# A change to a kernel

A Trainium2 kernel in raw Bass. Each change is traced through the code before it is run; then its result is given, and at the end why.

## The inputs

From the reference program:

~~~python
D_MODEL = 1024
BATCH = 1
SEQ = 512
DEPTH = 1
EPS = 1e-6
CONV_WIDTH = 4
N_BRANCHES = 3
GMLP_WIDTH = D_MODEL
GMLP_GROUPS = 8
GMLP_GROUP_DIM = GMLP_WIDTH // GMLP_GROUPS
GMLP_CHUNK = 128
LRU_WIDTH = D_MODEL
LRU_HEADS = 8
LRU_HEAD_DIM = LRU_WIDTH // LRU_HEADS
LRU_C = 8.0
SSD_WIDTH = D_MODEL
SSD_HEAD_DIM = 64
SSD_HEADS = SSD_WIDTH // SSD_HEAD_DIM
SSD_GROUPS = 4
SSD_HEADS_PER_GROUP = SSD_HEADS // SSD_GROUPS
SSD_STATE = 128
SSD_CHUNK = 128
SSD_CONV_DIM = SSD_WIDTH + 2 * SSD_GROUPS * SSD_STATE
MLP_HIDDEN = 4 * D_MODEL
GMLP_IN = 2 * GMLP_WIDTH
LRU_IN = 2 * LRU_WIDTH
SSD_IN = SSD_WIDTH + SSD_CONV_DIM + SSD_HEADS
GATE_IN = N_BRANCHES * D_MODEL
D_IN = GMLP_IN + LRU_IN + SSD_IN + GATE_IN
SPLIT_POINTS = (GMLP_IN,
                GMLP_IN + LRU_IN,
                GMLP_IN + LRU_IN + SSD_WIDTH,
                GMLP_IN + LRU_IN + SSD_WIDTH + SSD_CONV_DIM,
                GMLP_IN + LRU_IN + SSD_IN)
DEPTH_2 = 2
MEM_LEN = 256
D_FF = 2816
def setup_inputs(seed=0):
    out = dict(first_inputs(seed))
    for name, value in second_inputs(seed + 1).items():
        if name != "x":
            out[name + "_2"] = value
    return out
def setup_inputs(seed=0):
    import zlib
    import numpy as np
    out = dict(_drawn_inputs(seed))
    spreads = {}
    factors = {'lru_b_r': 5.982,
     'lru_b_i': 3.912,
     'ffn1_norm_2': 5.429,
     'mix_norm_2': 3.491,
     'conf_dw_b_2': 6.214,
     'conf_ln_g_2': 36.245,
     'conf_ln_b_2': 36.623,
     'xa_norm_2': 8.0,
     'mem_norm_2': 8.0,
     'ffn2_norm_2': 8.0,
     'final_norm_2': 32.283}
    for name, (base, spread) in spreads.items():
        noise = np.random.default_rng([zlib.crc32(name.encode()), seed]).standard_normal(out[name].shape)
        drawn = base * np.exp(spread * noise) if base else spread * noise
        out[name] = __import__('jax').numpy.asarray(drawn.astype(out[name].dtype))
    for name, factor in factors.items():
        out[name] = (out[name] * factor).astype(out[name].dtype)
    return out
~~~

## The kernel

This version passes the check below. Parts that the changes do not touch are left out, as marked.

~~~python
from contextlib import ExitStack
import numpy as np
import concourse.bass as bass
from concourse import mybir
P = 128
S = 512
D = 1024
KT = D // P
NB = S // P
MEM = 256
EPS = 1e-6
LN_EPS_2 = 1e-5
# ... lines 13 to 15 left out
HEADS2, IDXH = 8, 4
# ... lines 17 to 27 left out
BATCHES = [
# ... lines 29 to 33 left out
    [("ffn1_norm_2", 16), ("mix_norm_2", 16), ("xa_norm_2", 16), ("mem_norm_2", 16), ("ffn2_norm_2", 16)],
# ... lines 35 to 37 left out
for _b, _items in enumerate(BATCHES):
# ... lines 39 to 48 left out
for _l in range(2):
    for _i, _n in enumerate(FFN_PARTS):
        PHASES += [(f"f1u{_l}{_i}", _n, 8), (f"f1d{_l}{_i}", 4, _n)]
    PHASES += [(f"kidx{_l}", 1, 8), (f"qidx{_l}", 1, 8), (f"conv{_l}", 5, 8), (f"q{_l}", 2, 8), (f"k{_l}", 2, 8), (f"vv{_l}", 2, 8),
               (f"xk{_l}", 4, 8), (f"xv{_l}", 4, 8),
               (f"mwo{_l}", 4, 8), (f"xq{_l}", 4, 8), (f"xo{_l}", 4, 8)]
    for _i, _n in enumerate(FFN_PARTS):
        PHASES += [(f"f2u{_l}{_i}", _n, 8), (f"f2d{_l}{_i}", 4, _n)]
P0, NPAIR, KTS = {}, {}, {}
_at = 0
for _name, _n, _k in PHASES:
    P0[_name], NPAIR[_name], KTS[_name] = _at, _n, _k
# ... lines 61 to 65 left out
BY_TOKEN = [P0[f"{_n}{_l}"] + _i for _n in ("vv", "xv") for _l in range(2) for _i in range(NPAIR[f"{_n}{_l}"])]
# ... lines 67 to 109 left out
        self.sem, self.name, self.n = sem, name, 0
    def mark(self, *key):
        self.n += 1
        Signal.marks[self.name, key] = self.n
        return 1
    def at(self, *key):
        return Signal.marks.get((self.name, key), 1)
# ... lines 117 to 122 left out
def cut(t, i, n=S):
    if isinstance(i, int):
        return t[:, i * n:(i + 1) * n]
    return t[:, bass.ds(i * n, n)]
def build_program(nc, A, out):
    names = [n for n, _, _ in PHASES]
    last_pair = TOTAL - 1
    with ExitStack() as ctx:
# ... lines 131 to 157 left out
        arena_at = (nc.sbuf_base + 31) // 32 * 32
        arena = sb("arena", [P, size])
        mix_shape = [P, KT // 2, 4, HALF]
        key_shape = [P, KT, INDEX]
        key_hi = nc.alloc_sbuf_tensor_at("key_hi", key_shape, F32R, offset=arena_at + 14 * S * 4)
        key_lo = nc.alloc_sbuf_tensor_at("key_lo", key_shape, F32R, offset=arena_at + (14 * S + KT * INDEX) * 4)
# ... lines 164 to 169 stand in the diff
        def tmp(i, n=S):
            return temps[:, i * S:i * S + n]
        def at(off, *shape):
            n = int(np.prod(shape))
            assert off + n <= size, (off, shape, size)
            v = arena[:, off:off + n]
            if len(shape) == 1:
                return v
            dims = "abcd"[:len(shape)]
            return v.rearrange(f"p ({' '.join(dims)}) -> p {' '.join(dims)}", **dict(zip(dims[:-1], shape[:-1])))
# ... lines 180 to 187 left out
        s_mm, s_free = sem("s_panels_multiplied"), sem("s_pairs_evacuated")
# ... lines 189 to 194 left out
        full = signal("s_bank_full")
# ... lines 196 to 209 left out
        values_a, values_v = signal("s_memory_values_hi"), signal("s_memory_values_lo")
        xa_v, xa_a = signal("s_cross_vector"), signal("s_cross_act")
# ... lines 212 to 219 left out
        T = S
# ... lines 221 to 255 left out
        memn = arena[:, 0:8 * MEM]
# ... lines 257 to 281 left out
        mem_rstd = at(20 * T, MEM)
        xq = arena[:, 6 * T:14 * T]
        xk = arena[:, 14 * T:18 * T]
        xv = at(22 * T, 2, D)
        xp = [at(26 * T + i * MEM, MEM) for i in range(2)]
        xv_flat = arena[:, 22 * T:26 * T]
        def source(name, i):
            nk = KTS[name]
            l = int(name[-1]) if name[-1].isdigit() else 0
            def columns(W, c0, r0=0):
                v = W[r0:r0 + nk * P, bass.ds(c0, 256)].rearrange("(k p) n -> p k n", p=P)
                hk = nk // 2
                return [((slice(0, hk), slice(0, 256)), v[:, 0:hk, :]), ((slice(hk, nk), slice(0, 256)), v[:, hk:nk, :])]
            def two(W1, c1, W2, c2):
                return [((slice(0, 8), slice(0, P)), W1[:, bass.ds(c1, P)].rearrange("(k p) n -> p k n", p=P)),
                        ((slice(0, 8), slice(P, 256)), W2[:, bass.ds(c2, P)].rearrange("(k p) n -> p k n", p=P))]
# ... lines 298 to 310 left out
            if name == "dt":
                v = w_in[:, F_DT:F_DT + 16].rearrange("(k p) n -> p k n", p=P)
                return [((slice(a, a + 4), slice(0, 16)), v[:, a:a + 4, :]) for a in (0, 4)]
# ... lines 314 to 327 left out
            if n == "kidx":
                v = w2[:, 3072:3136].rearrange("(k p) n -> p k n", p=P)
                w = w2[:, 3136:3140].rearrange("(k p) n -> p k n", p=P)
                return [((slice(0, 8), slice(0, 64)), v), ((slice(0, 8), slice(64, INDEX)), w)]
# ... lines 332 to 334 left out
            W, c0 = {"mwo": ("w_out_2", 0), "xk": ("xa_wkv_2", 0), "xv": ("xa_wkv_2", D), "xq": ("xa_wq_2", 0),
                     "xo": ("xa_wo_2", 0)}[n]
# ... lines 337 to 339 left out
        steps = [(b, hh) for b in range(NB) for hh in range(HEADS2)]
# ... lines 341 to 352 left out
        last_selection = {i: n for n, i in enumerate((1, 5, 7, 9, 11, 13, 15, 17, 19), 7)}
# ... lines 354 to 373 left out
        adds = {x: a for a, x in enumerate(x for x in products if x[1])}
# ... lines 375 to 377 left out
        def side_of(name):
# ... lines 379 to 383 left out
            return 1 - int(name[-1]) if name[:-1] in ("xk", "xv", "mwo", "xq", "xo") else 0
        def normed_for(name):
            return (y_hi, y_lo) if side_of(name) else (xn_hi, xn_lo)
        def inner_of(name):
            return (xn_hi, xn_lo) if side_of(name) else (y_hi, y_lo)
        def norm_buffers(r):
            return (y_hi, y_lo) if 6 <= r <= 10 else (xn_hi, xn_lo)
        def rope_tile(key):
            kind_, t = key
# ... lines 393 to 398 stand in the diff
            return G[2 * (P0[f"xk{l}"] % 2) + k]
        def query_finished(i):
            return divmod((i + 3) // 2 + 2, 2) if -2 <= i <= 8 and i % 2 == 0 else None
        def att_p(s):
# ... lines 403 to 405 left out
        def kv_panel(l, p):
            name, i, k = ("xk", "xv")[p // 8] + str(l), p % 8 // 2, p % 2
# ... lines 408 to 455 left out
        def ssd_pe(pe, take, turn, panel_of_gb):
# ... lines 457 to 463 left out
            for g in range(4):
# ... lines 465 to 471 left out
                for c in range(NB):
                    cs = slice(c * P, (c + 1) * P)
# ... lines 474 to 484 left out
                for r in range(4):
# ... lines 486 to 491 left out
                    for c in range(NB):
                        cs = slice(c * P, (c + 1) * P)
                        m = pe.matmul(o[:, cs], xdt[:, c, 64 * r:64 * r + 64], head_m[r % 2][:, cs], start=True, stop=True)
                    m.then_inc(full.sem, full.mark("y", g, r))
                    if r % 2:
# ... lines 497 to 500 left out
                        for c in range(1, NB):
                            cs = slice(c * P, (c + 1) * P)
                            m = pe.matmul(carried[:, cs], st[:, c - 1, P * (r // 2):P * (r // 2) + P], ct[:, cs], start=True, stop=True)
                        m.then_inc(full.sem, full.mark("carried", g, r // 2))
        def dsa_pe(pe, l, take, turn, half_kv, rotate, part_of_mixed):
            other = 4 + 2 * (1 - P0[f"xk{l}"] % 2)
            score_in, turned_in, sums_in, out_in = (2, 3, other + 1), (other,), (0,), ((1,), (0,))
            def scores(s):
                b, hh = steps[s]
                w = (b + 1) * P
                if b == 0:
                    pe.wait_ge(rope_v.sem, rope_v.at("tile", l, "k", hh // 2))
                pair_banks = [take(("s", l, s + x), (dsa_v, ("s", l, s + x)), score_in) for x in range(2)]
                for x in range(2):
                    o = 64 * x
                    pe.matmul(pair_banks[x][:, 0:w], cut(qkv, hh // 2)[o:o + 64, b * P:(b + 1) * P],
                              cut(qkv, 4 + hh // 2)[o:o + 64, 0:w], start=True, stop=True)\
                      .then_inc(full.sem, full.mark("s", l, s + x))
# ... lines 519 to 526 left out
            for i in range(-3, len(steps)):
                if i == -1:
                    pe.wait_ge(s_free, P0[f"vv{l}"] + 2)
                if i % 2 and i + 3 < len(steps):
                    scores(i + 3)
# ... lines 532 to 559 left out
                part_of_mixed(l, k, (4, 5, 6, 7))
        def cross_pe(pe, l, take, turn, half_query, part_of_output):
            score_in, turned_in = (2, 3), (0, 1)
            first_other = 4 + 2 * (1 - P0[f"xo{l}"] % 2)
# ... lines 564 to 582 stand in the diff
                    part_of_output(l, 1, (2, 3))
                if i in head_at:
                    x = head_at[i]
                    pe.wait_ge(values_v.sem, values_v.at(l, 3))
                    pe.wait_ge(xa_v.sem, xa_v.at("pt", l, NB * x + NB - 1))
                    for d in range(2):
                        bank = take(("xo", l, x, d), (xa_v, ("lo", l, 2 * x + d)), out_in)
                        for t in range(2):
                            w = slice(t * D + (2 * x + d) * P, t * D + (2 * x + d + 1) * P)
                            for o, (a, low) in enumerate(((xv_hi, 0), (xv_hi, 1), (xv_lo, 0))):
                                m = pe.matmul(bank[:, :], a[:, w], xpt[:, x % 2, low, t, :], start=t == 0 and o == 0,
                                              stop=t == 1 and o == 2)
                        m.then_inc(full.sem, full.mark("xo", l, x, d))
                if i == 9:
                    scores(i + 3)
                if 0 <= i + 1 < len(cross_steps):
# ... lines 599 to 604 stand in the diff
        banks = {}
        @block.tensor
        def _(pe):
            banks.update(next=0, count=4, until=[None] * 8)
            def wide(on_):
                banks["count"] = 8 if on_ else 4
                if not on_:
                    for b in range(4, 8):
                        if banks["until"][b] is not None:
                            s_, k_ = banks["until"][b]
                            pe.wait_ge(s_.sem, s_.at(*k_))
                        banks["until"][b] = None
            def take(key, until, among=None):
# ... lines 618 to 623 left out
                if banks["until"][b] is not None:
                    s_, k_ = banks["until"][b]
                    pe.wait_ge(s_.sem, s_.at(*k_))
# ... lines 627 to 629 left out
            def sum_parts(bank, what):
                for t, part in enumerate(parts_of_sum(what)):
                    m = pe.matmul(bank[:, :], ones_r[:, :], part, start=t == 0, stop=t == 1)
                return m
            def turn(key, blocks, until, among=None):
                bank, m = take(key, until, among), None
                for o, src in enumerate(blocks):
# ... lines 637 to 639 left out
            def panel(k, bank, hi, lo, tiles, n, ready=None):
                m = None
                for kt in tiles:
                    if ready:
                        ready(k, kt)
                    for t, (a, b) in enumerate(((w_hi, hi), (w_hi, lo), (w_lo, hi))):
# ... lines 646 to 650 left out
            def pair(name, i, n, q, first, second, width, ready=None, after=None):
                if not isinstance(n, int) or n >= 2:
                    pe.wait_ge(s_free, n - 1)
                for k, (hi, lo) in enumerate((first, second)):
# ... lines 655 to 665 left out
            def blocks(name):
                nk, (hi, lo) = KTS[name], inner_of(name)
                late = (P0[name] - 1) % 2
                def product(i, m, bank, tiles, start):
                    j, ins = 7 * i + m, None
                    w_h, w_l = slot(w_hi, j, nk), slot(w_lo, j, nk)
                    for p in tiles:
# ... lines 673 to 683 left out
                        for t, (a, b) in enumerate(((w_h, b_h), (w_h, b_l), (w_l, b_h))):
# ... lines 685 to 753 left out
            for kt in range(KT):
                pe.wait_ge(norm_v.sem, norm_v.at("lo", 0, kt))
                for t, (a, b) in enumerate(((w_hi, n_hi), (w_hi, n_lo), (w_lo, n_hi))):
# ... lines 757 to 851 left out
            def half_query(l, x):
                i, k, n = x // 4, x % 4 // 2, P0[f"xq{l}"] + x // 4
                if x % 2 == 0:
# ... lines 855 to 858 left out
                    elif k == 0:
                        pe.wait_ge(xa_v.sem, xa_v.at("q", l, i - 1))
# ... lines 861 to 889 left out
            def part_of_output(l, k, tiles):
                n = P0[f"xo{l}"]
                if tiles[0] == 0:
                    if k == 0:
                        pe.wait_ge(xa_v.sem, xa_v.at("q", l, 3))
# ... lines 895 to 898 left out
                for kt in tiles:
                    pe.wait_ge(xa_v.sem, xa_v.at("lo", l, kt))
# ... lines 901 to 966 left out
            def values(l):
                hi, lo = normed_for(f"vv{l}")
                for i in range(2):
                    n = P0[f"vv{l}"] + i
                    pe.wait_ge(s_free, n - 1)
                    for k in range(2):
                        pe.wait_ge(s_wlo, 2 * n + k + 1)
                        for b in range(NB):
                            bank = G[2 * (n % 2) + b // 2][:, 256 * (b % 2):256 * (b % 2) + 256]
                            for kt in range(4 * k, 4 * k + 4):
                                x = slice(kt * S + b * P, kt * S + (b + 1) * P)
                                w = slice(kt % 4 * 256, kt % 4 * 256 + 256)
                                for t, (a, c) in enumerate(((hi, w_hi), (hi, w_lo), (lo, w_hi))):
# ... lines 980 to 1006 left out
            for l in range(2):
                def ffn(f, r):
                    for part in range(3):
# ... lines 1010 to 1016 left out
                        gemm(f"{f}d{l}{part}", inner_of(f"{f}d{l}{part}"), ready=y_ready(BASE[f"{f}d{l}{part}"][2], FFN_PARTS[part]),
# ... lines 1018 to 1026 left out
                for kt in range(KT):
                    pe.wait_ge(norm_v.sem, norm_v.at("lo", r + 1, kt))
                    for t, (a, b) in enumerate(((key_hi, hi), (key_hi, lo), (key_lo, hi))):
# ... lines 1030 to 1038 left out
                for i in range(1, 4):
                    n = P0[f"mwo{l}"] + i
                    pair(f"mwo{l}", i, n, n % 2, inner_of(f"mwo{l}"), inner_of(f"mwo{l}"), S)
# ... lines 1042 to 1045 left out
                pe.wait_ge(s_free, P0[f"xq{l}"])
                cross_pe(pe, l, take, turn, half_query, part_of_output)
                wide(False)
                for i in range(1, 4):
                    n = P0[f"xo{l}"] + i
                    pair(f"xo{l}", i, n, n % 2, inner_of(f"xo{l}"), inner_of(f"xo{l}"), S)
# ... lines 1052 to 1064 left out
        def ssd_act(act, link, after_panel_of_gb):
            for g in range(4):
# ... lines 1067 to 1071 left out
                def exponentials(r):
# ... lines 1073 to 1078 left out
                    part = slice(64 * (r % 2), 64 * (r % 2) + 64)
# ... lines 1080 to 1111 left out
        def mem_hi(act, l, j):
            act.activation(cut(normed_for(f"xk{l}")[0], j)[:, 0:MEM], cut(memn, j, MEM), ACT.Copy, scale=col("mem_norm_2", 8 * l + j))\
               .then_inc(norm_a.sem, norm_a.mark("mem_hi", l, j))
        def dsa_act(act, l, prep, product):
            mixed_, _ = inner_of(f"mwo{l}")
            def kv_out(p):
                name, i, k, n = kv_panel(l, p)
                if name[1] == "v":
                    if i == 0:
                        act.wait_ge(conv_a.sem, conv_a.at("product", l, *products[-1]))
                    act.activation(xv[:, :, i * 256:(i + 1) * 256], kv_bank(l, i % 2)[:, :].rearrange("p (t f) -> p t f", t=2),
                                   ACT.Copy).then_inc(s_free, 1)
                    return
                ins = act.activation(cut(xk, 2 * i + k, MEM), kv_bank(l, k)[:, 0:MEM], ACT.Copy)
# ... lines 1126 to 1181 left out
            return y_[:, 4 * S:8 * S].rearrange("p (t q) -> p t q", t=4)[:, :, b * P:(b + 1) * P]
        def out_bank(l, b):
            return B[BANK.get(("ot", l, b), 0)][:, :].rearrange("p (t q) -> p t q", t=4)
        def out_hi(act, l, b):
# ... lines 1186 to 1191 stand in the diff
                    act.wait_ge(xa_v.sem, xa_v.at("inverse", l, s))
                    act.activation(xp[s % 2], xp[s % 2], ACT.Copy, scale=small[:, 156 + s % 2:157 + s % 2])\
                       .then_inc(xa_a.sem, xa_a.mark("p", l, s))
                s = i + 2
                if s < len(cross_steps):
                    act.wait_ge(xa_v.sem, xa_v.at("neg", l, s))
                    if s >= 2:
                        act.wait_ge(full.sem, full.at("xp", l, s - 2))
                    act.activation(xp[s % 2], B[BANK.get(("xs", l, s), 0)][:, 0:MEM], ACT.Exp, scale=1.0 / 16.0,
                                   bias=small[:, 152 + s % 2:153 + s % 2],
                                   accum_out=small[:, 154 + s % 2:155 + s % 2]).then_inc(xa_a.sem, xa_a.mark("exp", l, s))
                if query_finished(i):
# ... lines 1204 to 1209 stand in the diff
                    act.wait_ge(full.sem, full.at("xp", l, s))
                    if b == 0 and x >= 2:
                        act.wait_ge(full.sem, full.at("xo", l, x - 2, 1))
                    act.activation(xpt[:, x % 2, 0, :, b * P:(b + 1) * P],
                                   B[BANK.get(("xp", l, s), 0)][:, 0:MEM].rearrange("p (t q) -> p t q", t=2), ACT.Copy)\
                       .then_inc(xa_a.sem, xa_a.mark("pt", l, s))
                if i in head_at:
                    x = head_at[i]
                    for d in range(2):
                        act.wait_ge(full.sem, full.at("xo", l, x, d))
                        act.activation(cut(inner_of(f"xo{l}")[0], 2 * x + d), B[BANK.get(("xo", l, x, d), 0)][:, :], ACT.Copy)\
                           .then_inc(xa_a.sem, xa_a.mark("hi", l, 2 * x + d))
        @block.scalar
        def _(act):
# ... lines 1224 to 1303 left out
            def swiglu(name, r=None, more=None):
                def body(i, n, q, landed):
                    down = BEFORE_BLOCKED.get(name)
                    last = down and i == NPAIR[name] - 1
                    if last:
# ... lines 1309 to 1318 left out
                        act.activation(cut(inner_of(name)[0], i), tmp(2 + q), ACT.Copy).then_inc(s_yh, 1)
# ... lines 1320 to 1332 left out
                    act.activation(cut(inner_of(name)[0], i), tmp(2 + q), ACT.Copy).then_inc(s_yh, 1)
# ... lines 1334 to 1356 left out
            def next_half_hi(name, x):
                n = P0[name] + 4
                k, half = x // 2, slice(4 * (x % 2), 4 * (x % 2) + 4)
# ... lines 1360 to 1418 left out
                    act.wait_ge(norm_v.sem, norm_v.at("summed", r, j - 2))
                act.activation(tmp(j % 2) if j else stat[:, :], cut(h, j), ACT.Square)\
                   .then_inc(norm_a.sem, norm_a.mark("square", r, j))
            def values_hi(l, c):
# ... lines 1423 to 1428 stand in the diff
                        act.wait_ge(norm_v.sem, norm_v.at("h", r, 2 * i))
                    else:
                        act.wait_ge(s_free, n + 1)
                    norm_tile(r, 2 * i + k, gain, g0)
                    if more_of:
                        more_of(2 * i + k)
                only_prep(name, more)
                if r < 14:
                    act.wait_ge(norm_v.sem, norm_v.at("summed", r, KT - 1))
                    sum_hi(act, "norm", stat[:, :], r)
                if r == 2:
                    act.wait_ge(norm_v.sem, norm_v.at("summed", 4, KT - 1))
                    sum_hi(act, "both", tmp(4), 4)
# ... lines 1442 to 1683 left out
            follow("wo", 1, "norm_mlp_g")
# ... lines 1685 to 1688 left out
            follow("down3", 2, "both_gains", 0, gained_square)
            def memory(i):
# ... lines 1691 to 1693 left out
                if i == 3:
                    root(3, MEM)
# ... lines 1696 to 1700 left out
            for l in range(2):
                def ffn(f, r):
                    for part in range(3):
# ... lines 1704 to 1706 left out
                        elif (f, l) == ("f1", 0) or f == "f1":
                            follow(f"{f}d{l}{part}", r + 1, "mix_norm_2", 8 * l)
                        elif l == 0:
                            follow(f"{f}d{l}{part}", 9, "ffn1_norm_2", 8)
                        else:
                            follow(f"{f}d{l}{part}", 14, more_of=gained)
# ... lines 1713 to 1715 left out
                for p, (name, i, k) in enumerate(mix):
                    n = P0[f"{name}{l}"] + i
                    prep(n, n % 2, LANDED[n + 1], k)
                    if p == 0:
                        for x, m in enumerate((ident, rot)):
# ... lines 1721 to 1756 left out
                                           scale=IDX_SCALE).then_inc(dsa_a.sem, dsa_a.mark("idx", l, b, x))
                    if p >= first_products:
                        n0 = (p - first_products) * PRODUCTS_EACH
# ... lines 1760 to 1766 stand in the diff
                prep(n, n % 2, LANDED[n + 1], 1)
                cross_act(act, l, prep)
                follow(f"xo{l}", r + 3, "ffn2_norm_2", 8 * l)
                ffn("f2", r + 3)
# ... lines 1771 to 1841 left out
        def sum_lo(dve, lo_of, what, value, *key):
            hi, lo = parts_of_sum(what)
            dve.wait_ge(sum_hi_a.sem, sum_hi_a.at(what, *key))
            lo_of(lo, value, hi).then_inc(sum_lo_v.sem, sum_lo_v.mark(what, *key))
# ... lines 1846 to 1889 left out
        def mem_lo(dve, l, j):
            hi, lo = normed_for(f"xk{l}")
            dve.wait_ge(norm_a.sem, norm_a.at("mem_hi", l, j))
            dve.scalar_tensor_tensor(cut(lo, j)[:, 0:MEM], cut(memn, j, MEM), col("mem_norm_2", 8 * l + j),
                                     cut(hi, j)[:, 0:MEM].bitcast(F32), ALU.mult, ALU.subtract)\
               .then_inc(norm_v.sem, norm_v.mark("mem_lo", l, j))
        def dsa_dve(dve, link, l, lo_of, prep_lo):
            mixed_ = inner_of(f"mwo{l}")
# ... lines 1898 to 1919 left out
            def out_tok(b):
                c = 8 * (b % 2)
                dve.wait_ge(full.sem, full.at("o", l, b, HEADS2 - 1))
                dve.wait_ge(dsa_a.sem, dsa_a.at("exp", l, 8 * b + HEADS2 - 1))
# ... lines 1924 to 1930 left out
            def out_lo(b):
                dve.wait_ge(split_a.sem, split_a.at("dsa", l, b))
                lo_of(block_of(mixed_[1], b), out_bank(l, b), block_of(mixed_[0], b)).then_inc(split_v.sem, split_v.mark("dsa", l, b))
            def conv_lo():
                for k in range(2):
                    dve.wait_ge(conv_a.sem, conv_a.at("hi", l, k))
                    lo_of(cut(mixed_[1], k), cv[k], cut(mixed_[0], k)).then_inc(conv_v.sem, conv_v.mark("lo", l, k))
            for i in range(-3, len(steps)):
# ... lines 1939 to 1949 left out
                if p is not None:
                    name, _, k, n = kv_panel(l, p)
                    prep_lo(n, n % 2, k)
# ... lines 1953 to 1956 left out
                if i == short_step + 1:
                    for k in range(2):
                        dve.wait_ge(conv_a.sem, conv_a.at("hi", l, 2 + k))
                        lo_of(cut(mixed_[1], 2 + k), tmp(2 + k), cut(mixed_[0], 2 + k)).then_inc(conv_v.sem, conv_v.mark("short_lo", l, k))
# ... lines 1961 to 1969 left out
                if i == root_step + 1:
                    for k in range(2):
                        dve.tensor_tensor(cv[k], cv[k], stat[:, :], ALU.mult).then_inc(conv_v.sem, conv_v.mark("ln", l, k))
# ... lines 1973 to 1978 stand in the diff
                dve.wait_ge(xa_a.sem, xa_a.at("pt", l, s))
                lo_of(lo, B[BANK.get(("xp", l, s), 0)][:, 0:MEM].rearrange("p (t q) -> p t q", t=2), hi)\
                    .then_inc(xa_v.sem, xa_v.mark("pt", l, s))
            def maximum(s):
                m = small[:, 168 + s % 2:169 + s % 2]
                dve.wait_ge(full.sem, full.at("xs", l, s))
                link(dve.tensor_reduce(m, B[BANK.get(("xs", l, s), 0)][:, 0:MEM], AX.X, ALU.max))
                dve.tensor_scalar(small[:, 152 + s % 2:153 + s % 2], m, -1.0 / 16.0, None, ALU.mult)\
                   .then_inc(xa_v.sem, xa_v.mark("neg", l, s))
            for i in range(-2, len(cross_steps)):
                s = i + 1
                if 0 <= s < len(cross_steps):
                    dve.wait_ge(xa_a.sem, xa_a.at("exp", l, s))
                    dve.reciprocal(small[:, 156 + s % 2:157 + s % 2], small[:, 154 + s % 2:155 + s % 2])\
                       .then_inc(xa_v.sem, xa_v.mark("inverse", l, s))
                if i + 2 < len(cross_steps):
                    maximum(i + 2)
                if query_finished(i):
                    x, k = query_finished(i)
                    n = P0[f"xq{l}"] + x
                    if x == 3:
                        query(l, x, k)
                    prep_lo(n, n % 2, k)
                    if x < 3:
# ... lines 2003 to 2008 stand in the diff
                        dve.wait_ge(xa_a.sem, xa_a.at("hi", l, 2 * x + d))
                        lo_of(cut(inner_of(f"xo{l}")[1], 2 * x + d), B[BANK.get(("xo", l, x, d), 0)][:, :],
                              cut(inner_of(f"xo{l}")[0], 2 * x + d))\
                            .then_inc(xa_v.sem, xa_v.mark("lo", l, 2 * x + d))
        @block.vector
        def _(dve):
# ... lines 2015 to 2029 left out
            def prep_lo(n, q, k):
                if isinstance(n, int) and n + 1 > last_pair:
                    return
                if isinstance(n, int) and n + 1 in ONE_PANEL and k == 1:
                    return
                if isinstance(n, int) and n + 1 in ONE_PANEL:
                    dve.wait_ge(s_whi, 2 * n + 4)
                    dve.tensor_tensor(key_lo[:, :, :], raw[:, 1 - q, :, 0:INDEX], key_hi[:, :, :].bitcast(F32),
                                      ALU.subtract).then_inc(s_wlo, 2)
                    return
                dve.wait_ge(s_whi, 2 * n + (k + 3))
                if isinstance(n, int):
                    dve.tensor_tensor(weights_part(w_lo, n + 1, k), raw_part(n + 1, k),
                                      weights_part(w_hi, n + 1, k).bitcast(F32), ALU.subtract).then_inc(s_wlo, 1)
                else:
                    dve.tensor_tensor(w_lo[:, k], raw[:, 1 - q, :, k * P:(k + 1) * P], w_hi[:, k].bitcast(F32), ALU.subtract)\
                       .then_inc(s_wlo, 1)
            def only_prep(name, extra=None):
                def body(i, n, q, landed):
                    for k in range(2):
                        prep_lo(n, q, k)
# ... lines 2051 to 2055 left out
            def lo_of(dst, value, hi):
                return dve.tensor_tensor(dst, value, hi.bitcast(F32), ALU.subtract)
# ... lines 2058 to 2068 left out
            def operand_lo(name, i, m):
# ... lines 2070 to 2074 left out
                ins = lo_of(slot(w_lo, j, nk), operand(n, m, nk), slot(w_hi, j, nk))
# ... lines 2076 to 2079 left out
            def next_half_lo(name, x):
                n = P0[name] + 4
                k, half = x // 2, slice(4 * (x % 2), 4 * (x % 2) + 4)
# ... lines 2083 to 2086 left out
                ins = lo_of(w_lo[:, k, half, :], raw[:, n % 2, half, k * P:(k + 1) * P], w_hi[:, k, half, :])
# ... lines 2088 to 2100 left out
            def mix_lo(name, p, kind_, values):
                dve.wait_ge(mix_a.sem, mix_a.at(name, p, kind_))
                lo_of(m_lo[:, p, kind_, :], values[kind_], m_hi[:, p, kind_, :]).then_inc(mix_lo_v.sem, mix_lo_v.mark(name, p, kind_))
# ... lines 2104 to 2173 left out
            def residual(name, scale=1.0, more=None):
                def body(i, n, q, landed):
                    for k in range(2):
# ... lines 2177 to 2183 left out
                        prep_lo(n, q, k)
# ... lines 2185 to 2187 left out
            def follow(name, scale, r, gain=None, g0=0, more_of=None):
                def body(i, n, q, landed):
                    for k in range(2):
                        if k == 0:
                            dve.wait_ge(s_free, n)
                        product(n, k)
                        j = 2 * i + k
                        ins = dve.scalar_tensor_tensor(cut(h, j), G[2 * q + k][:, :], scale, cut(h, j), ALU.mult, ALU.add)
                        if k == 1:
                            ins.then_inc(s_free, 1)
                        else:
                            ins.then_inc(norm_v.sem, norm_v.mark("h", r, j))
                        prep_lo(n, q, k)
                        if k == 1:
                            dve.wait_ge(s_free, n + 1)
                        norm_tile(r, j, gain, g0)
                        if more_of:
                            more_of(j)
                loop_pairs(dve, name, body, unroll=True)
                if r < 14:
                    sum_lo(dve, lo_of, "norm", stat[:, :], r)
                if r == 2:
                    sum_lo(dve, lo_of, "both", tmp(4), 4)
# ... lines 2211 to 2229 left out
            def squared_relu(name, r=None):
                def body(i, n, q, landed):
# ... lines 2232 to 2234 left out
                    def low(k):
                        dve.wait_ge(s_yh, 2 * i + (BASE[name][1] + k + 1))
                        lo_of(cut(y_lo, 2 * i + k), tmp(4 + k), cut(y_hi, 2 * i + k)).then_inc(s_yl, 1)
# ... lines 2238 to 2300 left out
            def swiglu(name, r=None, more=None):
                def body(i, n, q, landed):
# ... lines 2303 to 2309 left out
                    if last:
# ... lines 2311 to 2330 left out
                        lo_of(cut(inner_of(name)[1], i), odd, cut(inner_of(name)[0], i)).then_inc(s_yl, 1)
# ... lines 2332 to 2355 left out
                    lo_of(cut(inner_of(name)[1], i), tmp(2 + q), cut(inner_of(name)[0], i)).then_inc(s_yl, 1)
# ... lines 2357 to 2498 left out
            def mixed_lo(g):
                dve.wait_ge(gmlp_a.sem, gmlp_a.at("hi", g))
                lo_of(cut(b_lo, g), tmp(4 + g % 2), cut(b_hi, g)).then_inc(gmlp_v.sem, gmlp_v.mark("lo", g))
# ... lines 2502 to 2588 left out
            def lru_lo(j):
                dve.wait_ge(lru_a.sem, lru_a.at("hi", j))
                lo_of(cut(b_lo, j), cut(lru_y, j), cut(b_hi, j)).then_inc(lru_v.sem, lru_v.mark("lo", j))
# ... lines 2592 to 2622 left out
            for i in range(NPAIR["xbc"]):
                n = P0["xbc"] + i
                q = n % 2
                for k in range(2):
                    j = 2 * i + k
                    prep_lo(n, q, k)
# ... lines 2629 to 2644 left out
            def after_panel_of_gb(p):
                i, k = p // 2, p % 2
                n = P0["gb"] + i
                prep_lo(n, n % 2, k)
# ... lines 2649 to 2662 left out
            def group_norm(g):
# ... lines 2664 to 2667 left out
                for k in range(2):
                    j = 2 * g + k
                    dve.wait_ge(z_a.sem, z_a.at("hi", j))
                    lo_of(cut(b_lo, j), tmp(4 + k), cut(b_hi, j)).then_inc(z_v.sem, z_v.mark("lo", j))
            for i in range(NPAIR["z"]):
                n = P0["z"] + i
                q = n % 2
                for k in range(2):
                    prep_lo(n, q, k)
# ... lines 2677 to 2688 left out
            for i in range(NPAIR["cgate"]):
                n = P0["cgate"] + i
                for k in range(2):
                    prep_lo(n, n % 2, k)
# ... lines 2693 to 2699 left out
            for i in range(NPAIR["cmix"]):
                n = P0["cmix"] + i
                q = n % 2
                for k in range(2):
# ... lines 2704 to 2713 left out
                    prep_lo(n, q, k)
                    dve.wait_ge(split_a.sem, split_a.at("merged", j))
                    lo_of(cut(y_lo, j), cut(merged, j), cut(y_hi, j)).then_inc(split_v.sem, split_v.mark("merged", j))
            follow("wo", 1.0, 1, "norm_mlp_g")
# ... lines 2718 to 2721 left out
            follow("down3", 1.0, 2, "both_gains", 0, gained_square)
            def memory(i):
                if i == 0:
                    for j in range(0, KT, 2):
                        dve.wait_ge(full.sem, full.at("mem", j))
                        dve.tensor_copy(mem_t[:, j * MEM:(j + 2) * MEM], B[BANK.get(("mem", j), 0)][:, :])\
                           .then_inc(turn_v.sem, turn_v.mark("mem", j))
                if i == 2:
                    dve.wait_ge(turn_v.sem, turn_v.at("mem", 6))
                    dve.wait_ge(norm_a.sem, norm_a.at("square", 3))
                    for half in (4 * MEM, 2 * MEM):
                        link(dve.tensor_tensor(mem_squares[:, 0:half], mem_squares[:, 0:half], mem_squares[:, half:2 * half], ALU.add))
                    dve.tensor_tensor(stat[:, 0:MEM], mem_squares[:, 0:MEM], mem_squares[:, MEM:2 * MEM], ALU.add)\
                       .then_inc(norm_v.sem, norm_v.mark("summed", 3, KT - 1))
                if i == 3:
                    norm_var(3, MEM)
                if i == 4:
                    norm_rstd(3, MEM, mem_rstd)
                if i in (5, 6):
                    half = slice(4 * (i - 5) * MEM, 4 * (i - 4) * MEM)
                    link(dve.tensor_tensor(memn[:, half].rearrange("p (j m) -> p j m", j=KT // 2),
                                           mem_t[:, half].rearrange("p (j m) -> p j m", j=KT // 2),
                                           mem_rstd[:, None, :].to_broadcast([P, KT // 2, MEM]), ALU.mult))
# ... lines 2745 to 2759 left out
            for l in range(2):
                def ffn(f, r):
                    for part in range(3):
# ... lines 2763 to 2767 left out
                        elif f == "f1":
                            follow(f"{f}d{l}{part}", 0.5, r + 1, "mix_norm_2", 8 * l)
                        elif l == 0:
                            follow(f"{f}d{l}{part}", 0.5, 9, "ffn1_norm_2", 8)
                        else:
                            follow(f"{f}d{l}{part}", 0.5, 14)
# ... lines 2774 to 2780 left out
                for p, (name, i, k) in enumerate(mix):
# ... lines 2782 to 2784 left out
                    prep_lo(n, q, k)
# ... lines 2786 to 2832 left out
                        index_scores(dve, link, l, *index_heads[p])
                    for key in rotations.get(p, ()):
                        rope(dve, link, l, key, rope_part)
                    if p in selections:
# ... lines 2837 to 2843 stand in the diff
                follow(f"mwo{l}", 1.0, r + 2, "xa_norm_2", 8 * l, values_lo)
                def query(l, x, k):
                    n = P0[f"xq{l}"] + x
                    if k == 0:
                        dve.wait_ge(s_free, n)
                    product(n, k)
                    ins = dve.tensor_tensor(cut(xq, 2 * x + k), (query_bank(l, k) if x else B[2 + k])[:, :], rstd[:, :], ALU.mult)
                    if k:
                        ins.then_inc(s_free, 1)
                    else:
                        ins.then_inc(xa_v.sem, xa_v.mark("q", l, x))
                n = P0[f"xq{l}"]
                norm_var(r + 2)
                prep_lo(n, n % 2, 0)
# ... lines 2858 to 2864 stand in the diff
            dve.wait_ge(full.sem, full.at("norm", 14))
            dve.tensor_scalar(x_sums, B[BANK.get(("norm", 14), 0)][:, 0:NB], 1.0 / D, EPS, ALU.mult, ALU.add)\
               .then_inc(norm_v.sem, norm_v.mark("var", 14))
            dve.wait_ge(norm_a.sem, norm_a.at("std", 14))
# ... lines 2869 to 2879 left out
        def _(pool):
# ... lines 2881 to 2888 left out
            for g, w in enumerate(("lru_w_r", "lru_w_i")):
# ... lines 2890 to 2903 left out
            for l in range(2):
                for (kind_, t, k), a in adds.items():
# ... lines 2906 to 2909 left out
                    for x in range(2):
                        part = slice(x * S // 2, (x + 1) * S // 2)
# ... lines 2912 to 2931 left out
NAMES = ["x", "norm_mix_g", "w_in", "b_gate", "gmlp_ln_g", "gmlp_ln_b", "gmlp_w_s", "gmlp_b_s", "lru_conv_w", "lru_conv_b",
# ... lines 2933 to 2936 left out
         "conf_ln_b_2", "sc_dw_2", "w_out_2", "xa_norm_2", "mem_norm_2", "xa_wq_2", "xa_wkv_2", "xa_wo_2",
# ... lines 2938 to 2954 left out
~~~

## The check

Each version is built for the chip and then run in the instruction-level simulator with its race detector on. The run must end, and the outputs must be finite and agree with the reference within bounds. A version can fail by a data race, a semaphore race, a deadlock, NaN or inf, wrong values, a read of memory that it has not written, or a refusal by the build. The simulator fills memory that was never written with NaN and refuses most reads of bytes that still belong to an earlier tile.

## Change 1, to the kernel above

~~~diff
--- before.py
+++ after.py
@@ -164,6 +164,9 @@
         xv_hi = nc.alloc_sbuf_tensor_at("xv_hi", [P, 2 * D], F32R, offset=arena_at + 18 * S * 4)
         xv_lo = nc.alloc_sbuf_tensor_at("xv_lo", [P, 2 * D], F32R, offset=arena_at + 22 * S * 4)
         xpt = nc.alloc_sbuf_tensor_at("xpt", [P, 2, 2, 2, S], F32R, offset=arena_at + 27 * S * 4)
+        xq_lo = nc.alloc_sbuf_tensor_at("xq_lo", [P, 8 * S], F32R, offset=arena_at + 6 * S * 4)
+        xk_lo = nc.alloc_sbuf_tensor_at("xk_lo", [P, 4 * S], F32R, offset=arena_at + 14 * S * 4)
+        xk_hi = nc.alloc_sbuf_tensor_at("xk_hi", [P, 4 * S], F32R, offset=arena_at + 31 * S * 4)
         temps_r = nc.alloc_sbuf_tensor_at("temps_r", [P, 6 * S], F32R, offset=temps_at)
         m_hi = nc.alloc_sbuf_tensor_at("m_hi", mix_shape, F32R, offset=arena_at + 21 * S * 4)
         m_lo = nc.alloc_sbuf_tensor_at("m_lo", mix_shape, F32R, offset=arena_at + 29 * S * 4)
@@ -393,6 +396,9 @@
             return {"q": lambda: cut(qkv, t), "k": lambda: cut(qkv, 4 + t), "qi": lambda: cut(qi, t), "ki": lambda: ki}[kind_]()
         cross_steps = [(x, b) for x in range(4) for b in range(NB)]
         head_at = {3: 0, 9: 1, 12: 2, 15: 3}
+        KEYS_AT = {0: 0, 1: 1, 6: 2, 7: 3}
+        def query_hi(l, x, d):
+            return cut(inner_of(f"xo{l}")[d], 4 + x)
         def query_bank(l, k):
             return G[2 * (P0[f"xo{l}"] % 2) + k]
         def kv_bank(l, k):
@@ -564,19 +570,26 @@
             out_in = (first_other, first_other + 1)
             def scores(s):
                 x, b = cross_steps[s]
+                if s == 0:
+                    pe.wait_ge(values_v.sem, values_v.at(l, "keys", 3))
                 if b == 0:
-                    pe.wait_ge(s_free, P0[f"xq{l}"] + x + 1)
+                    pe.wait_ge(xa_v.sem, xa_v.at("query_lo", l, x, 1))
                 bank = take(("xs", l, s), (xa_a, ("exp", l, s)), score_in)
                 for d in range(2):
-                    m = pe.matmul(bank[:, 0:MEM], cut(xq, 2 * x + d)[:, b * P:(b + 1) * P], cut(xk, 2 * x + d, MEM),
-                                  start=d == 0, stop=d == 1)
+                    of_block = slice(b * P, (b + 1) * P)
+                    q_hi, q_lo = query_hi(l, x, d)[:, of_block], cut(xq_lo, 2 * x + d)[:, of_block]
+                    k_hi, k_lo = cut(xk_hi, 2 * x + d, MEM), cut(xk_lo, 2 * x + d, MEM)
+                    for o, (q_, k_) in enumerate(((q_hi, k_hi), (q_hi, k_lo), (q_lo, k_hi))):
+                        m = pe.matmul(bank[:, 0:MEM], q_, k_, start=d == 0 and o == 0, stop=d == 1 and o == 2)
                 m.then_inc(full.sem, full.mark("xs", l, s))
             for i in range(-3, len(cross_steps)):
                 if i + 3 < 12:
                     half_query(l, i + 7)
                 for k, kt in {10: ((0, 0),), 11: ((0, 1), (0, 2)), 13: ((0, 3), (1, 0)), 14: ((0, 4), (1, 1))}.get(i, ()):
                     part_of_output(l, k, (kt,))
-                if i + 3 < len(cross_steps) and i != 9:
+                if i + 3 < len(cross_steps) and i not in (-3, 1, 5, 9):
+                    if i == -2:
+                        scores(0)
                     scores(i + 3)
                 if i == len(cross_steps) - 1:
                     part_of_output(l, 0, (5,))
@@ -599,6 +612,8 @@
                     pe.wait_ge(xa_a.sem, xa_a.at("p", l, i + 1))
                     turn(("xp", l, i + 1), [xp[(i + 1) % 2][:, t * P:(t + 1) * P] for t in range(2)],
                          (xa_v, ("pt", l, i + 1)), turned_in)
+                if i in (1, 5):
+                    scores(i + 3)
             part_of_output(l, 1, (4, 5))
             part_of_output(l, 0, (6, 7))
             part_of_output(l, 1, (6, 7))
@@ -1186,6 +1201,15 @@
             act.wait_ge(full.sem, full.at("ot", l, b))
             act.activation(block_of(inner_of(f"mwo{l}")[0], b), out_bank(l, b), ACT.Copy).then_inc(split_a.sem, split_a.mark("dsa", l, b))
         def cross_act(act, l, prep):
+            def queries_hi(x, d):
+                if d:
+                    act.wait_ge(s_free, P0[f"xq{l}"] + x + 1)
+                else:
+                    act.wait_ge(xa_v.sem, xa_v.at("q", l, x))
+                act.activation(query_hi(l, x, d), cut(xq, 2 * x + d), ACT.Copy)\
+                   .then_inc(xa_a.sem, xa_a.mark("query_hi", l, x, d))
+            for d in range(2):
+                queries_hi(0, d)
             for i in range(-2, len(cross_steps)):
                 s = i + 1
                 if 0 <= s < len(cross_steps):
@@ -1204,6 +1228,7 @@
                     x, k = query_finished(i)
                     n = P0[f"xq{l}"] + x
                     prep(n, n % 2, LANDED[n + 1], k)
+                    queries_hi(x, k)
                 s = i + 1
                 if 0 <= s < len(cross_steps):
                     x, b = cross_steps[s]
@@ -1423,6 +1448,15 @@
                 act.wait_ge(s_free, P0[f"xv{l}"] + 4)
                 act.wait_ge(full.sem, full.at("o", l, NB - 1, HEADS2 - 1))
                 act.activation(cut(xv_hi, c), cut(xv_flat, c), ACT.Copy).then_inc(values_a.sem, values_a.mark(l, c))
+            def keys_hi(l, c):
+                act.wait_ge(s_free, P0[f"xv{l}"] + 4)
+                act.wait_ge(full.sem, full.at("o", l, NB - 1, HEADS2 - 1))
+                act.activation(cut(xk_hi, c), cut(xk, c), ACT.Copy).then_inc(values_a.sem, values_a.mark(l, "keys", c))
+            def keys_or_values_hi(l, j):
+                if j in KEYS_AT:
+                    keys_hi(l, KEYS_AT[j])
+                else:
+                    values_hi(l, j - 2)
             def follow(name, r, gain=None, g0=0, more_of=None):
                 def more(i, k, n):
                     if k == 0:
@@ -1760,7 +1794,7 @@
                         for x in products[n0:n0 + PRODUCTS_EACH]:
                             tap_product(act, l, *x)
                 dsa_act(act, l, prep, product)
-                follow(f"mwo{l}", r + 2, "xa_norm_2", 8 * l, lambda j: values_hi(l, j - 2) if 2 <= j < 6 else None)
+                follow(f"mwo{l}", r + 2, "xa_norm_2", 8 * l, lambda j: keys_or_values_hi(l, j))
                 n = P0[f"xq{l}"]
                 prep(n, n % 2, LANDED[n + 1], 0)
                 root(r + 2)
@@ -1973,6 +2007,12 @@
             out_tok(NB - 1)
             out_lo(NB - 1)
         def cross_dve(dve, link, l, lo_of, prep_lo, query):
+            def queries_lo(x, d):
+                dve.wait_ge(xa_a.sem, xa_a.at("query_hi", l, x, d))
+                lo_of(cut(xq_lo, 2 * x + d), cut(xq, 2 * x + d), query_hi(l, x, d)).then_inc(xa_v.sem, xa_v.mark("query_lo", l, x, d))
+            for d in range(2):
+                queries_lo(0, d)
+            prep_lo(P0[f"xq{l}"], P0[f"xq{l}"] % 2, 1)
             def turned_lo(s):
                 x, b = cross_steps[s]
                 hi, lo = (xpt[:, x % 2, low, :, b * P:(b + 1) * P] for low in range(2))
@@ -2003,6 +2043,8 @@
                         query(l, x, k)
                 if 0 <= i + 1 < len(cross_steps):
                     turned_lo(i + 1)
+                if query_finished(i):
+                    queries_lo(*query_finished(i))
                 if i in head_at:
                     x = head_at[i]
                     for d in range(2):
@@ -2837,7 +2879,11 @@
                         select(dve, link, *selections[p])
                 dsa_dve(dve, link, l, lo_of, prep_lo)
                 def values_lo(j):
-                    if 2 <= j < 6:
+                    if j in KEYS_AT:
+                        c = KEYS_AT[j]
+                        dve.wait_ge(values_a.sem, values_a.at(l, "keys", c))
+                        lo_of(cut(xk_lo, c), cut(xk, c), cut(xk_hi, c)).then_inc(values_v.sem, values_v.mark(l, "keys", c))
+                    else:
                         dve.wait_ge(values_a.sem, values_a.at(l, j - 2))
                         lo_of(cut(xv_lo, j - 2), cut(xv_flat, j - 2), cut(xv_hi, j - 2))\
                             .then_inc(values_v.sem, values_v.mark(l, j - 2))
@@ -2858,7 +2904,6 @@
                 norm_rstd(r + 2)
                 for k in range(2):
                     query(l, 0, k)
-                prep_lo(n, n % 2, 1)
                 cross_dve(dve, link, l, lo_of, prep_lo, query)
                 follow(f"xo{l}", 1.0, r + 3, "ffn2_norm_2", 8 * l)
                 ffn("f2", r + 3)
~~~

### Trace

1. Hunks in order.
 - Allocations: `xq_lo` at 6·S, `xk_lo` at 14·S, `xk_hi` at 31·S, each in arena units of S floats; context shows `xpt` at 27·S.
 - Helpers: `KEYS_AT` and `query_hi`, which uses blocks 4..7 of both halves of `inner_of("xo")`.
 - `cross_pe`: each score becomes six split matmuls, with new waits ("keys", "query_lo"). Scores 0, 4 and 8 move in the loop; the late ones follow the turn at i = 1 and 5.
 - `cross_act`: `queries_hi`, marking `xa_a`.
 - `keys_hi` in the mwo follow, marking `values_a`; the follow's lambda now covers all j.
 - `cross_dve`: `queries_lo`, and the moved second `prep_lo`.
 - `values_lo`: key parts for j in 0, 1, 6, 7.

2. Key chain. `KEYS_AT = {0: 0, 1: 1, 6: 2, 7: 3}` covers c = 0..3, each one block of S = 512 floats, so 4·512 = 2048 = 8·MEM: all of `xk`. ACT copies `xk` into `xk_hi` after `s_free >= P0["xv"] + 4`. DVE waits on `values_a.at(l, "keys", c)` and writes `xk_lo` over `xk` in place, the same elements in the same order. PE waits for "keys" 3 before score 0; DVE emits c = 0, 1, values 0..3, then c = 2, 3, so mark 3 is the last of the eight. Every key is split by then.

3. Query chain. Does `xq_lo` destroy `xq` before ACT has copied it? `queries_lo` waits on "query_hi" for the same x and d, and that mark sits on the ACT copy. PE waits on `query_lo` (x, 1) at b == 0; (x, 0) comes earlier on the same counter. ACT's waits are `xa_v` "q" for d = 0 and `s_free` for d = 1, matching the increments in `query`. This closes.

4. Deadlock at the start. PE i = -3 issues `half_query(l, 4)`, the first half of query panel pair 1, and i = -2 issues `half_query(l, 5)` before `scores(0)`. DVE does `queries_lo(0, 0)`, `queries_lo(0, 1)`, then `prep_lo(..., 1)`. ACT issues `queries_hi(0, 0..1)` first in `cross_act`, needing only `query(l, 0, k)`, which DVE has done before `cross_dve`. Its `prep` of the second half stands before `cross_act`, so the moved `prep_lo` finds its input. No cycle appears in the printed lines.

5. Later queries. `query_finished(-2)` = divmod(2, 2) = (1, 0); i = 0 gives (1, 1); i = 2 (2, 0); i = 4 (2, 1); i = 6 (3, 0); i = 8 (3, 1). `scores(4)` at PE i = 1 follows (1, 1) at DVE i = 0. DVE reaches the end of trip 0 needing `turned_lo(1)`, whose turn PE issues at i = 0. `scores(8)` after the turn at i = 5 follows (2, 1) at DVE i = 4, which needs turn 5, issued at PE i = 4. This order closes, and explains the move.

6. Query storage. Blocks 4 and 5 of `inner_of("xo")` are overwritten by head 2 (2x+d = 4, 5) at i = 12, blocks 6 and 7 by head 3. ACT waits on `full` "xo" of that head; PE issues it after `scores(15)` of the same trip, and the Trainium skill's TensorE page says MATMULs complete in program order. The reads of query_hi are over.

7. Bytes of `xk_hi`. `xpt` is `[P, 2, 2, 2, S]`, 8·S floats, so 27S..35S. Index x % 2 has stride 2·2·S = 4S: slot 0 is 27S..31S and slot 1 is 31S..35S. `xk_hi` has 4·S floats at 31S: exactly 31S..35S. Question: is slot 1 written while the high keys are still read? Inside slot 1, low = 0 takes 31S..32S (t = 0) and 32S..33S (t = 1); low = 1 takes 33S..35S. In `xk_hi`, head x occupies (31+x)S..(32+x)S: head 1 is 32S..33S, head 2 33S..34S, head 3 34S..35S.

8. First write to slot 1: s = 4, x = 1, b = 0, on ACT in trip i = 3: `act.activation(xpt[:, x % 2, 0, :, b * P:(b + 1) * P], ...)`, columns 0:128 of 31S and of 32S. It waits on `full.at("xp", l, 4)`; its `b == 0 and x >= 2` wait does not apply at x = 1. PE signals "xp" 4 by the turn at i = 3. PE then enters i = 4 and issues `scores(7)`, x = 1, b = 3, whose d = 0 operand is `cut(xk_hi, 2, MEM)`, floats 512..767 from 31S: 32S columns 0..255. Columns 0..127 are the ones ACT writes.

9. Does anything order the two? `scores(7)` takes a bank of `score_in = (2, 3)`, which waits on "exp" 5. ACT issues exp 5 at i = 3 (s = i + 2) ahead of pt 4 in the same trip. b = 3 brings no query wait. `half_query(l, 11)` at i = 4 has an odd x, so the printed waits under `x % 2 == 0` are not taken; its remaining lines are left out, but its panel was prepared at trip 0 (`query_finished(0)`), well ahead of pt 4. The write and the PE read are thus unordered.

10. Beyond that pair: DVE's `turned_lo(4)` writes low = 1 at columns 0:128 of 33S and 34S, inside the high keys of heads 2 and 3. PE's `scores(8)` at i = 5 follows a turn whose bank, among (0, 1), waits on pt 4, so there the keys are read after being overwritten by probabilities. Those scores are wrong on every schedule. Nothing rewrites `xk_hi` in between; `keys_hi` ran only in the mwo follow.

11. Legality: the new operands are F32R in SBUF, 128 partitions, with 256 output columns in one bank; ACT and DVE copies are ordinary. `xk_hi` ends at 35S, as `xpt` does, so no space grows.

12. Weighing: the split, the waits and the issue order hold together, but `xk_hi` shares all its bytes with slot 1 of `xpt`, which is filled from score step 4 while heads 1 to 3 still need the keys. The first meeting is ACT's pt 4 write against PE's `scores(7)` read, with no semaphore between them, so the race detector should report it ahead of the wrong values that follow from steps 8 to 11 on.

Verdict before the run: it fails with a data race (chance of passing: 4 in 100).

### Result

The version failed with a data race.

~~~text
RaceCondition: Single-core race (core 0)
WRITE(xpt_53) without proper synchronization with prior op READ(xk_hi_56) which is PE instruction #8632, but this WRITE is only synchronized with PE instructions through #8619.
Prior Instruction I-11882 :  PE Matmult wait:S[s_cross_act]>=20 out=[dt.float32@B3_set:[[512, 128], [1, 256]]] in=[dt.float32r@xk_hi_56_set+512:[[2048, 128], [1, 256]], dt.float32r@xn_hi_set+2944:[[4096, 128], [1, 128]]] start_tensor_calc=True stop_tensor_calc=False tile_size=(128, 128) tile_position=(0, 0) 
Current Instruction I-22420 : ACT Activation wait:S[s_bank_full]>=260 out=[dt.float32r@xpt_53_set+2048:[[4096, 128], [512, 2], [1, 128]]] in=[dt.float32@B0_set:[[512, 128], [1, 256]], 0, 1, 0] func=ActivationFunctionType.Copy  update:S[s_cross_act]++1
~~~

## Trying a fix

Steps 7 to 9 found this fault: I-22420 is the pt 4 write at `xpt`+2048, and I-11882 is the `scores(7)` read at `xk_hi`+512, PE #8632 against #8619. Keeping `xpt` to one slot, each head emptied before the next, frees 31S..35S.

~~~diff
--- before.py
+++ after.py
@@ -164,5 +164,5 @@
         xv_hi = nc.alloc_sbuf_tensor_at("xv_hi", [P, 2 * D], F32R, offset=arena_at + 18 * S * 4)
         xv_lo = nc.alloc_sbuf_tensor_at("xv_lo", [P, 2 * D], F32R, offset=arena_at + 22 * S * 4)
-        xpt = nc.alloc_sbuf_tensor_at("xpt", [P, 2, 2, 2, S], F32R, offset=arena_at + 27 * S * 4)
+        xpt = nc.alloc_sbuf_tensor_at("xpt", [P, 2, 2, S], F32R, offset=arena_at + 27 * S * 4)
         xq_lo = nc.alloc_sbuf_tensor_at("xq_lo", [P, 8 * S], F32R, offset=arena_at + 6 * S * 4)
         xk_lo = nc.alloc_sbuf_tensor_at("xk_lo", [P, 4 * S], F32R, offset=arena_at + 14 * S * 4)
@@ -396,5 +396,5 @@
             return {"q": lambda: cut(qkv, t), "k": lambda: cut(qkv, 4 + t), "qi": lambda: cut(qi, t), "ki": lambda: ki}[kind_]()
         cross_steps = [(x, b) for x in range(4) for b in range(NB)]
-        head_at = {3: 0, 9: 1, 12: 2, 15: 3}
+        head_at = {3: 0, 7: 1, 11: 2, 15: 3}
         KEYS_AT = {0: 0, 1: 1, 6: 2, 7: 3}
         def query_hi(l, x, d):
@@ -604,5 +604,5 @@
                             w = slice(t * D + (2 * x + d) * P, t * D + (2 * x + d + 1) * P)
                             for o, (a, low) in enumerate(((xv_hi, 0), (xv_hi, 1), (xv_lo, 0))):
-                                m = pe.matmul(bank[:, :], a[:, w], xpt[:, x % 2, low, t, :], start=t == 0 and o == 0,
+                                m = pe.matmul(bank[:, :], a[:, w], xpt[:, low, t, :], start=t == 0 and o == 0,
                                               stop=t == 1 and o == 2)
                         m.then_inc(full.sem, full.mark("xo", l, x, d))
@@ -1234,7 +1234,7 @@
                     x, b = cross_steps[s]
                     act.wait_ge(full.sem, full.at("xp", l, s))
-                    if b == 0 and x >= 2:
-                        act.wait_ge(full.sem, full.at("xo", l, x - 2, 1))
-                    act.activation(xpt[:, x % 2, 0, :, b * P:(b + 1) * P],
+                    if b == 0 and x >= 1:
+                        act.wait_ge(full.sem, full.at("xo", l, x - 1, 1))
+                    act.activation(xpt[:, 0, :, b * P:(b + 1) * P],
                                    B[BANK.get(("xp", l, s), 0)][:, 0:MEM].rearrange("p (t q) -> p t q", t=2), ACT.Copy)\
                        .then_inc(xa_a.sem, xa_a.mark("pt", l, s))
@@ -2016,5 +2016,5 @@
             def turned_lo(s):
                 x, b = cross_steps[s]
-                hi, lo = (xpt[:, x % 2, low, :, b * P:(b + 1) * P] for low in range(2))
+                hi, lo = (xpt[:, low, :, b * P:(b + 1) * P] for low in range(2))
                 dve.wait_ge(xa_a.sem, xa_a.at("pt", l, s))
                 lo_of(lo, B[BANK.get(("xp", l, s), 0)][:, 0:MEM].rearrange("p (t q) -> p t q", t=2), hi)\
~~~

`xpt` now ends at 31S, where `xk_hi` begins. Heads 1 and 2 move to trips 7 and 11, so PE issues each head's products before the next head's first turn, and ACT's wait on "xo" x - 1 guards the reuse. Blocks 4 and 5 hold queries 0 and 1, dead after `scores(7)`. The risk is a deadlock from the earlier heads or a left-out line; the printed waits form no cycle. Chance of passing: 84 in 100.

The patched version passed the check.

The run bears out that giving `xpt` one slot and moving heads 1 and 2 to trips 7 and 11 removes the clash; the patched version was not run on a chip. It cures the fault and keeps the whole split. Given up is the second slot: the next head's probabilities now wait for the previous head's products. The new "xo" x - 1 wait was not tested alone; "xp" already implies it through PE's order.

## Why change 1 failed

Two tensors placed by offset may share bytes only if, on each shared byte, the last use of a value through one is ordered before the write through the other that replaces it. An instruction that reads and rewrites the same elements in place, as `lo_of` does with `xk` and `xk_lo`, is itself that last use. Before the change the keys lay outside `xpt`, in `xk` at 14S to 18S, and slot reuse was covered by ACT's "xo" x - 2 wait.

A chip would be harmed: the Trainium skill's architecture page calls unsynced access to the same memory a real hazard, and the code's own order overwrites later keys (not run).

The trace in hindsight. The forecast was right: steps 7 to 9 named the shared bytes, the exact pair and the missing order, and the message confirms both access patterns. Step 4 mislabels one call: by `x // 4, x % 4 // 2` a query pair takes four `half_query` calls, so `half_query(l, 4)` is half of the first panel of pair 1, not half of the pair. Step 5 is wrong that its order explains the move: `scores(4)` needs turn 1 and `scores(8)` needs turn 5, which PE issues in trips 0 and 4, so by the printed waits both would also close at the top of trips 1 and 5. In step 6, "of the same trip" holds for head 2 only; head 3 comes in trip 15, three trips after `scores(15)`. Step 10's second fault follows from the code, but the run stopped before showing it; the patched version does not have it, because the probabilities left those bytes. Step 9 touched left-out lines of `half_query`, and the message settles that they order nothing here. The waits of steps 2 and 3 and the query storage of step 6 stay in the patched version, which passed. There head 2 overwrites blocks 4 and 5 in trip 11 instead of 12, still after the last read of queries 0 and 1.

To carry over. When a change lays a new tensor over an existing one by offset, work out the byte range of each slot of both and, on the bytes that they share, compare the last use of each value with the write that replaces it.
